# A change to a kernel

A Trainium2 kernel in raw Bass. Each change is traced through the code before it is run; then its result is given, and at the end why.

## The inputs

From the reference program:

~~~python
D_MODEL = 2048
BATCH = 1
SEQ = 256
DEPTH = 1
DEC_BATCH = 8
DEC_SEQ = 16
PAST_LEN = 128
CHUNK = 64
HEAD_DIM = 128
A_HEADS = 8
A_LEFT_CHUNKS = 8
A_WINDOW = A_LEFT_CHUNKS * CHUNK
REL_CLIP = 128
B_HEADS = 8
FOX_QBLOCK = 128
A_WIDTH = A_HEADS * HEAD_DIM
B_WIDTH = B_HEADS * HEAD_DIM
PEER_HEADS = 8
PEER_NKEYS = 128
PEER_EXPERTS = PEER_NKEYS * PEER_NKEYS
PEER_TOPK = 16
PEER_QDIM = 256
PEER_HALF = PEER_QDIM // 2
PEER_TOK_BLOCK = 64
FORGET_BIAS_INIT = 3.0
EPS = 1e-6
IN_SPLITS = (A_WIDTH, A_WIDTH, A_WIDTH, B_WIDTH, B_WIDTH, B_WIDTH, B_HEADS, D_MODEL, D_MODEL)
IN_WIDTH = sum(IN_SPLITS)
ATT_SCALE = HEAD_DIM ** -0.5
kernel_name = "hybrid_stream_chunkband_fox_peer_step"
_drawn_inputs = setup_inputs
def setup_inputs(seed: int = 0) -> dict:
    key = jax.random.key(seed)
    ks = jax.random.split(key, 24)
    nrm = lambda k, shape, scale: jax.random.normal(k, shape, jnp.float32) * scale
    la = min(A_WINDOW, PAST_LEN)
    return {
        "x_prompt": nrm(ks[0], (BATCH, SEQ, D_MODEL), 1.0),
        "x_sample": nrm(ks[1], (DEC_BATCH, DEC_SEQ, D_MODEL), 1.0),
        "cache_a_k": nrm(ks[2], (DEPTH, DEC_BATCH, la, A_HEADS, HEAD_DIM), 1.0),
        "cache_a_v": nrm(ks[3], (DEPTH, DEC_BATCH, la, A_HEADS, HEAD_DIM), 1.0),
        "cache_b_k": nrm(ks[4], (DEPTH, DEC_BATCH, PAST_LEN, B_HEADS, HEAD_DIM), 1.0),
        "cache_b_v": nrm(ks[5], (DEPTH, DEC_BATCH, PAST_LEN, B_HEADS, HEAD_DIM), 1.0),
        "cache_b_lf": jax.nn.log_sigmoid(FORGET_BIAS_INIT + nrm(ks[6], (DEPTH, DEC_BATCH, PAST_LEN, B_HEADS), 1.0)),
        "ln1": 1.0 + nrm(ks[7], (DEPTH, D_MODEL), 0.02),
        "w_in": nrm(ks[8], (DEPTH, D_MODEL, IN_WIDTH), D_MODEL ** -0.5),
        "b_f": FORGET_BIAS_INIT + nrm(ks[9], (DEPTH, B_HEADS), 0.5),
        "qn_a": 1.0 + nrm(ks[10], (DEPTH, HEAD_DIM), 0.02),
        "kn_a": 1.0 + nrm(ks[11], (DEPTH, HEAD_DIM), 0.02),
        "qn_b": 1.0 + nrm(ks[12], (DEPTH, HEAD_DIM), 0.02),
        "kn_b": 1.0 + nrm(ks[13], (DEPTH, HEAD_DIM), 0.02),
        "rel_bias": nrm(ks[14], (DEPTH, A_HEADS, 2 * REL_CLIP + 1), 0.1),
        "w_br_a": nrm(ks[15], (DEPTH, A_WIDTH, D_MODEL), A_WIDTH ** -0.5),
        "w_br_b": nrm(ks[16], (DEPTH, B_WIDTH, D_MODEL), B_WIDTH ** -0.5),
        "w_out": nrm(ks[17], (DEPTH, D_MODEL, D_MODEL), D_MODEL ** -0.5),
        "ln2": 1.0 + nrm(ks[18], (DEPTH, D_MODEL), 0.02),
        "w_pq": nrm(ks[19], (DEPTH, D_MODEL, PEER_HEADS * PEER_QDIM), D_MODEL ** -0.5),
        "sub_keys": nrm(ks[20], (DEPTH, 2, PEER_NKEYS, PEER_HALF), PEER_HALF ** -0.5),
        "peer_u": nrm(ks[21], (DEPTH, PEER_EXPERTS, D_MODEL), D_MODEL ** -0.5),
        "peer_v": nrm(ks[22], (DEPTH, PEER_EXPERTS, D_MODEL), PEER_HEADS ** -0.5),
    }
def setup_inputs(seed=0):
    import zlib
    import numpy as np
    out = dict(_drawn_inputs(seed))
    spreads = {}
    factors = {'ln1': 2.809, 'qn_a': 6.964, 'qn_b': 5.464, 'kn_b': 2.753, 'rel_bias': 3.186, 'ln2': 4.038}
    for name, (base, spread) in spreads.items():
        noise = np.random.default_rng([zlib.crc32(name.encode()), seed]).standard_normal(out[name].shape)
        drawn = base * np.exp(spread * noise) if base else spread * noise
        out[name] = __import__('jax').numpy.asarray(drawn.astype(out[name].dtype))
    for name, factor in factors.items():
        out[name] = (out[name] * factor).astype(out[name].dtype)
    return out
~~~

## The kernel

This version passes the check below. Parts that the changes do not touch are left out, as marked.

~~~python
from contextlib import ExitStack
import concourse.bass as bass
from concourse import mybir
F32 = mybir.dt.float32
U32 = mybir.dt.uint32
ALU = mybir.AluOpType
ACT = mybir.ActivationFunctionType
AX = mybir.AxisListType.X
P = 128
D = 2048
KT = D // P
TT = 3
T = TT * P
CW = 512
HC = CW // P
NCH = D // CW
KP = 4
NP = KT // KP
HEADS = 8
# ... lines 20 to 22 left out
SQ = P // STREAMS
# ... lines 24 to 36 left out
ATT_SCALE = float(P) ** -0.5
# ... lines 38 to 40 left out
CHUNKS = 6 * GROUPS + 5 * NCH
GATES, OUT, PQ = 6 * GROUPS, 6 * GROUPS + 3 * NCH, 6 * GROUPS + 4 * NCH
class Count:
    def __init__(self, sem, by=1):
        self.sem, self.value, self.by = sem, 0, by
# ... lines 46 to 48 left out
class Place:
# ... lines 50 to 56 left out
    def next(self, halves, i):
        steps = []
        for _ in range(halves):
            tau, half = divmod(self.halves + self.in_pass, 2)
            steps.append((tau if i is None else i * PASS_TURNS + tau, half))
            if i is None:
# ... lines 63 to 68 left out
class Front:
    def __init__(self, sem, name, tiles, chunk0, streams):
        self.tiles, self.n, self.tokens, self.chunk0, self.streams = tiles, len(tiles), len(tiles) * P, chunk0, streams
# ... lines 72 to 77 stand in the diff
        self.turned = sem(f"turned_{name}")
        self.placed = sem(f"placed_{name}")
        self.lfb_ready = sem(f"lfb_ready_{name}")
# ... lines 81 to 110 left out
    def after(self, c, s=NP - 1):
# ... lines 112 to 122 left out
def build(nc, a):
    with ExitStack() as ctx:
        def sb(name, shape, dt=F32):
            return ctx.enter_context(nc.sbuf_tensor(name, shape, dt))
        def sem(name):
            return ctx.enter_context(nc.semaphore(name))
        xTr = sb("xTr", [P, KT, 2 * P])
        xTs = sb("xTs", [P, KT, P])
# ... lines 131 to 154 left out
        gains = sb("gains", [P, 4, P])
        ln1s = sb("ln1s", [P, KT])
        bfs = sb("bfs", [P, HEADS])
        wf = sb("wf", [P, KT, HEADS])
        lf = sb("lf", [P, TT, HEADS])
        lfw = sb("lfw", [P, 2, TT, HEADS])
        clf = sb("clf", [P, HEADS, STREAMS])
        subT = sb("subT", [P, 2, P])
        ssq = sb("ssq", [P, 2, TT])
        rstd = sb("rstd", [P, 2, TT])
        nwork = sb("nwork", [P, TT])
# ... lines 166 to 169 left out
        eidx = sb("eidx", [P, TT, SLOTS], U32)
        gates = sb("gates", [P, TT, SLOTS])
# ... lines 172 to 175 left out
        ps = ctx.enter_context(nc.psum_tensor("ps", [P, 8, CW], F32))
# ... lines 177 to 180 left out
        cij = pwork[:, 896:1152].bitcast(U32).rearrange("p (s k) -> p s k", s=2)
        cijf = pwork[:, 1152:1408].rearrange("p (s k) -> p s k", s=2)
        bmax = pwork[:, 1408:1416]
# ... lines 184 to 192 stand in the diff
        biasS_loaded = sem("biasS_loaded")
# ... lines 194 to 206 stand in the diff
        cache_loaded = [sem("ck_loaded"), sem("cv_loaded")]
        best_ready = sem("best_ready")
        gate_exp = sem("gate_exp")
# ... lines 210 to 214 left out
        S = Front(sem, "s", (2,), 0, True)
        R = Front(sem, "r", (0, 1), CHUNKS, False)
        def lay(F, xT, att, y, h, mixed, xn2, prob):
            F.xT, F.h = xT, h
            F.yT = y.rearrange("p (s j n) -> p s j n", s=2, j=HEADS)
# ... lines 220 to 239 left out
        S.junk, R.junk = rows[:, 0, :], work[:, 0:D]
        xTs_flat = xTs[:, :, :].rearrange("p k n -> p (k n)")
        xTr_flat = xTr[:, :, :].rearrange("p k n -> p (k n)")
# ... lines 243 to 245 left out
        ER = Experts(sem, "r", 0, 2 * TURNS, [wflat[:, n, :] for n in range(NP)], [rows[:, n, :] for n in range(4)])
        block = ctx.enter_context(nc.Block())
        @block.sync
        def _(sp):
            def chunk(n, pieces):
                for s, (w, k0, col) in enumerate(pieces):
                    sp.wait_ge(piece_done, NP * n + s + 1)
                    if not isinstance(n, int):
                        sp.sem_inc(sp_turn, 1)
                    src = w[k0 * P:(k0 + KP) * P, bass.ds(col, CW)].rearrange("(k p) c -> p k c", p=P)
                    sp.dma_start(wring[:, s, :, :], src).then_inc(w_loaded[s], 16)
# ... lines 257 to 263 stand in the diff
                    br, g = G // GROUPS, G % GROUPS
                    for c in range(3):
                        chunk(c0 + 3 * G + c, full(a["w_in"], (3 * br + c) * WIDTH + g * CW))
                with sp.Fori(0, NCH) as i:
                    n = i * 3 + (c0 + GATES)
                    chunk(n, full(a["w_in"], GCOL + i * CW))
                    chunk(n + 1, full(a["w_in"], GCOL + D + i * CW))
                    chunk(n + 2, [(a["w_br_a"], 0, i * CW), (a["w_br_a"], KP, i * CW),
                                  (a["w_br_b"], 0, i * CW), (a["w_br_b"], KP, i * CW)])
                sp.wait_ge(F.y_copied, 2 * HEADS)
                sp.wait_ge(F.v_stored, 16 * 2 * GROUPS * F.n)
                sp.dma_start(F.h, a["x"][F.tiles[0] * P:(F.tiles[-1] + 1) * P, :].rearrange("(t p) d -> p t d", p=P)
                             ).then_inc(F.x_again, 16)
                with sp.Fori(0, NCH) as i:
                    chunk(i + (c0 + OUT), full(a["w_out"], i * CW))
                sp.wait_ge(F.mixed, F.n * NCH)
                sp.dma_start(ln2b, a["ln2"].partition_broadcast(P)).then_inc(F.ln2_loaded, 16)
                with sp.Fori(0, NCH) as i:
                    chunk(i + (c0 + PQ), full(a["w_pq"], i * CW))
            sp.wait_ge(ES.v_free, len(ES.vrow) + SLOTS)
            sp.dma_start(a["y"][2 * P:T, :], hs[:, :]).then_inc(y_stored, 16)
            for t in range(2):
                sp.wait_ge(ER.v_free, len(ER.vrow) + SLOTS * (t + 1))
                sp.dma_start(a["y"][t * P:(t + 1) * P, :], R.h[:, t, :]).then_inc(y_stored, 16)
            sp.wait_ge(y_stored, 16 * TT)
        @block.gpsimd
        def _(pool):
            order = Count(made)
            def link(ins):
                order.inc(ins)
                pool.wait_ge(made, order.value)
# ... lines 295 to 297 left out
            for dst, src in ((bfs[:, :], a["b_f"].partition_broadcast(P)),
                             (wf[:, :, :], a["w_f"].rearrange("p (k h) -> p k h", k=KT)),
                             (clf[:, :, :], a["clf"].rearrange("p (h b) -> p h b", h=HEADS)),
                             (subT[:, :, :], a["subT"].rearrange("p (s n) -> p s n", s=2)),
                             (gains[:, 0, :], a["qn_a"].partition_broadcast(P)),
                             (gains[:, 1, :], a["kn_a"].partition_broadcast(P)),
# ... lines 304 to 312 stand in the diff
            link(select(tri[:, :], ALU.is_ge, 0, [[1, P]], -1, 0.0))
            link(pool.memset(stri[:, :], 1.0))
            link(select(stri[:, :], ALU.is_gt, 0, [[-1, P]], 1, 0.0))
            starts, ends = [[-SQ, STREAMS], [0, SQ]], [[SQ, STREAMS], [0, SQ]]
            link(pool.tensor_copy(triB[:, :], tri[:, :]))
            link(select(triB[:, :].rearrange("p (b n) -> p b n", b=STREAMS), ALU.is_ge, 0, starts, 1, 0.0))
            link(pool.tensor_scalar_mul(ntri[:, :], tri[:, :], -1.0))
            link(pool.tensor_scalar_mul(ntriB[:, :], triB[:, :], -1.0))
            link(pool.iota(iota16[:, :], pattern=[[1, TOPK]], base=0, channel_multiplier=0,
                           allow_small_or_imprecise_dtypes=True))
            link(pool.memset(maskC[:, :], 0.0))
            link(select(maskC[:, :], ALU.is_ge, 0, [[-1, P]], 1, MASKED))
            link(pool.tensor_copy(maskO[:, :], maskC[:, :]))
            link(select(maskO[:, :].rearrange("p (b n) -> p b n", b=STREAMS), ALU.is_gt, SQ, ends, -1, MASKED))
            assert order.value == CONSTS
            for w, rel in enumerate(("relC", "relD")):
                pool.dma_start(biasS[:, w, :, :], a[rel].rearrange("p (h n) -> p h n", h=HEADS)
                               ).then_inc(biasS_loaded, 16)
            def load_caches(G):
# ... lines 332 to 334 left out
                for sm, dst, src, used in ((cache_loaded[0], ckT, a[k], S.st_done), (cache_loaded[1], cv, a[w], S.y_done)):
                    if G:
                        pool.wait_ge(used, HC * G)
# ... lines 338 to 343 stand in the diff
            select(own, ALU.is_gt, SQ, [[0, HEADS]] + ends, -1, MASKED).then_inc(masksS_ready, 1)
            for G in range(2 * GROUPS):
                if G:
                    load_caches(G)
                br, cols = "ab"[G // GROUPS], slice((G % GROUPS) * CW, (G % GROUPS + 1) * CW)
                pool.wait_ge(S.head_normed, 2 * G + 2)
# ... lines 350 to 357 stand in the diff
                               ).then_inc(biasR_loaded, 16)
            pool.wait_ge(biasR_loaded, 32)
            select(biasR[:, 1, :, CHUNK:P], ALU.is_ge, -CHUNK, [[0, HEADS], [0, P - CHUNK]], 1,
                   MASKED).then_inc(masksR_ready, 1)
            eflat = eidx[:, :, :].rearrange("p t s -> p (t s)")
            def gather(E, table, row, loaded, free, count, col):
                pool.wait_ge(free, count)
                pool.sem_inc(pool_turn, 1)
                pool.indirect_dma_start(row, None, table[:, :], bass.IndirectOffsetOnAxis(ap=col, axis=0)
                                        ).then_inc(loaded, 16)
            def turn(E, tau, at, first=False):
                if not first:
                    pool.wait_ge(E.u_free, tau * TURN)
                    pool.sem_inc(pool_turn, 1)
# ... lines 372 to 402 left out
            pool.wait_ge(S.k_stored, 16 * 2 * GROUPS)
            pool.wait_ge(R.k_stored, 16 * 2 * GROUPS * 2)
            pool.wait_ge(lf_stored, 16)
        @block.tensor
        def _(pe):
            mm = pe.matmul
            sk = dict(skip_group_check=True)
            pe.sem_inc(piece_done, NP)
            def part(F, n, s, src, k0, bank, kt=KT):
                pe.wait_ge(w_loaded[s], (n + 1) * 16)
                for k in range(KP):
                    for t in range(F.n):
                        last = mm(ps[:, bank + t, :], src[:, k0 + k, t * P:(t + 1) * P], wring[:, s, k, :],
                                  start=(k0 + k == 0), stop=(k0 + k == kt - 1))
                last.then_inc(piece_done, 1)
# ... lines 418 to 420 left out
            def turn_tiles(F, u0, ready, done, read, src):
                for t in range(F.n):
# ... lines 423 to 426 left out
                    for j in range(HC):
                        last = pe.transpose(ps[:, 6 + u % 2, j * P:(j + 1) * P], src(t)[:, j * P:(j + 1) * P],
                                            ident[:, :])
                    last.then_inc(done, 1)
            def group(F, G, fill):
                br, H0, n, c0 = G // GROUPS, HC * G, F.n, F.chunk0
                if G == 0:
                    chunk(F, c0 + 3 * G, F.xT, 0)
                    chunk(F, c0 + 3 * G + 1, F.xT, 2)
                if not F.streams:
# ... lines 437 to 449 stand in the diff
                part(F, c0 + 3 * G + 2, 3, F.xT, 3 * KP, F.v_bank)
                turn_tiles(F, 2 * n * G + n, F.head_normed, F.turned, F.placed, lambda t: normed[:, t, :])
# ... lines 452 to 456 left out
                if F.streams:
# ... lines 458 to 460 left out
                def cached_scores(j):
                    if H0 + j:
                        pe.wait_ge(F.st_copied, H0 + j)
                    out = ps[:, 3, 0:P]
                    if br:
                        mm(out, stri[:, :], clfb[:, j, :, :].rearrange("p b n -> p (b n)"), start=True, stop=True)
                    for b in range(STREAMS):
                        last = mm(out[:, b * SQ:(b + 1) * SQ], ckT[:, j, b, :], q_of(j, 0)[:, b * SQ:(b + 1) * SQ],
                                  start=(not br and b == 0), stop=True, **sk)
                    last.then_inc(F.st_done, 1)
                def scores(j):
# ... lines 472 to 474 left out
                    A = ps[:, 4 + j % 2, :]
# ... lines 476 to 485 left out
                    last = None
                    for m, left, right in extra:
                        last = mm(A[:, m * P:(m + 1) * P], left[:, :], right[:, :], start=False, stop=True, **sk)
                    if F.streams:
                        pe.wait_ge(F.st_copied, H + 1)
                        last = mm(A[:, 0:P], cst[:, j % 2, :], ident[:, :], start=False, stop=True, **sk)
                    elif last is None:
                        last = mm(A[:, 3 * P:3 * P + 1], ident[:, :], ident[:, 0:1], start=False, stop=True, **sk)
                    last.then_inc(F.s_done, 1)
                def turn_probs(j):
# ... lines 496 to 499 left out
                    for m in range(F.blocks):
                        last = pe.transpose(ps[:, 6, m * P:(m + 1) * P], F.prob[:, j % 2, m * P:(m + 1) * P],
                                            ident[:, :])
                    last.then_inc(F.pt_done, 1)
                def values(j):
# ... lines 505 to 508 left out
                    Y = ps[:, 7, :]
# ... lines 510 to 513 left out
                    if F.streams:
                        pe.wait_ge(cache_loaded[1], 16 * (G + 1))
                        mm(Y[:, 0:P], vh(0), pt(1), start=True, stop=True, **sk)
                        for b in range(STREAMS):
                            last = mm(Y[:, b * SQ:(b + 1) * SQ], cv[:, j, b, :], pt(0)[:, b * SQ:(b + 1) * SQ],
                                      start=False, stop=True, **sk)
                    else:
                        mm(Y[:, 0:P], vh(0), pt(0), start=True, stop=True, **sk)
                        mm(Y[:, P:2 * P], vh(0), pt(1), start=False, stop=True, **sk)
                        last = mm(Y[:, P:2 * P], vh(1), pt(2), start=False, stop=True, **sk)
                    last.then_inc(F.y_done, 1)
                def score(j):
                    if F.streams:
# ... lines 527 to 531 left out
                for j in range(HC):
                    turn_probs(j)
                    if j + 2 < HC:
                        if F.streams:
                            cached_scores(j + 2)
                    fill()
                    values(j)
# ... lines 539 to 552 stand in the diff
                for G in range(2 * GROUPS):
                    pieces = iter([(c, s) for c in range(2) for s in range(NP)])
                    def fill():
                        c, s = next(pieces)
                        part(F, c0 + 3 * (G + 1) + c, s, F.xT, KP * s, 2 * c)
                    group(F, G, fill)
                    assert next(pieces, None) is None
                pe.wait_ge(F.y_copied, 2 * HEADS)
                pe.wait_ge(F.pt_copied, 2 * HEADS)
                def gates_and_branches(i, filled=False):
                    g0 = c0 + GATES
                    read = 3 * n * 2 * GROUPS
                    if not filled:
                        pe.wait_ge(F.mix_read, i * (2 * n) + n)
                        chunk(F, i * 3 + g0, F.xT, 0)
# ... lines 568 to 575 left out
                    for t in range(n):
                        pe.wait_ge(F.mixed, i * n + t + 1)
                        pe.wait_ge(F.m_placed, i * n + t + 1)
                        for j in range(HC):
                            last = pe.transpose(ps[:, 6 + t % 2, j * P:(j + 1) * P], stage[:, t, j * P:(j + 1) * P],
                                                ident[:, :])
                        last.then_inc(F.m_turned, 1)
# ... lines 583 to 590 left out
                for t in range(n):
                    pe.wait_ge(F.xn2_ready, t + 1)
                    for q in range(KT // HC):
# ... lines 594 to 596 left out
                        for j in range(HC):
                            last = pe.transpose(ps[:, 6 + c % 2, j * P:(j + 1) * P],
                                                F.xn2[:, t, (q * HC + j) * P:(q * HC + j + 1) * P], ident[:, :])
                        last.then_inc(F.n_turned, 1)
                pe.wait_ge(F.n_placed, n * KT // HC)
                pe.wait_ge(F.h_ready, n * NCH)
                def keys(i):
                    turn_tiles(F, n * i, F.pq_read, F.pq_turned, F.pq_placed, lambda t: stage[:, t, :])
                    for t in range(n):
# ... lines 606 to 609 left out
                        for j in range(HC):
                            last = mm(ps[:, 4 + u % 2, j * P:(j + 1) * P], F.pqT[:, j, t * P:(t + 1) * P],
                                      subT[:, j % 2, :], start=(j == 0), stop=True, **sk)
                        last.then_inc(F.key_done, 1)
# ... lines 614 to 620 left out
            front(S)
            front(R)
        @block.scalar
        def _(act):
            roots = [0]
            def root(v):
                roots[0] += 1
                act.wait_ge(ss_ready, roots[0])
                act.activation(v, v, ACT.Sqrt).then_inc(root_done, 1)
            def expert_gelu(E, tau):
                act.wait_ge(E.u_free, tau * TURN + (TURN + len(E.urow)))
                if not (isinstance(tau, int) and tau == 0):
                    act.wait_ge(E.acts_ready, tau)
# ... lines 634 to 653 stand in the diff
                    return ps[:, bank, :].rearrange("p (j n) -> p j n", j=HC)
                def place(u0, dst, turned, placed):
                    for t in range(n):
# ... lines 657 to 659 left out
                def scale(t):
                    return rstd[:, 0, t0 + t:t0 + t + 1]
                for G in range(2 * GROUPS):
                    H0, br, cols = HC * G, "ab"[G // GROUPS], slice((G % GROUPS) * CW, (G % GROUPS + 1) * CW)
                    for c in range(2):
                        act.wait_ge(piece_done, F.after(3 * G + c))
                        for t in range(n):
# ... lines 667 to 669 left out
                            act.activation(stage[:, t, :], ps[:, 2 * c + t, :], ACT.Copy, scale=scale(t)
                                           ).then_inc(F.proj_read, 1)
                        if c:
                            place(2 * n * G, F.qT, F.turned, F.placed)
# ... lines 674 to 681 stand in the diff
                        act.wait_ge(F.v_stored, 16 * n * G)
                    for t in range(n):
                        act.activation(F.v[:, t, :], ps[:, F.v_bank + t, :], ACT.Copy, scale=scale(t)).then_inc(F.proj_read, 1)
                    place(2 * n * G + n, F.kT, F.turned, F.placed)
                    if not F.streams:
                        act.wait_ge(F.head_normed, 2 * n * (G + 1))
# ... lines 688 to 693 stand in the diff
                        if F.streams:
                            act.wait_ge(F.st_done, H0 + j + 1)
                            act.activation(cst[:, j % 2, :], ps[:, 3, 0:P], ACT.Copy).then_inc(F.st_copied, 1)
                    def exps(j):
                        act.wait_ge(F.max_ready, H0 + j + 1)
                        for w, (m, k) in enumerate(F.segments):
                            x = F.prob[:, j % 2, m * P:(m + k) * P]
                            last = act.activation(x, x, ACT.Exp, bias=nmax[:, j % 2, w:w + 1],
                                                  accum_out=rowsum[:, j % 2, w:w + 1])
                        last.then_inc(F.exp_done, 1)
                    def copy_probs(j):
                        act.wait_ge(F.pt_done, H0 + j + 1)
                        act.activation(F.probT[:, j % 2, :], ps[:, 6, 0:F.blocks * P], ACT.Copy
                                       ).then_inc(F.pt_copied, 1)
                    def copy_y(j):
                        H = H0 + j
                        act.wait_ge(F.y_done, H + 1)
                        act.activation(F.yT[:, H // HEADS, H % HEADS, :], ps[:, 7, 0:F.tokens], ACT.Copy
# ... lines 712 to 716 left out
                    for j in range(HC):
                        copy_probs(j)
                        if j + 2 < HC:
                            copy_cached(j + 2)
                        copy_y(j)
# ... lines 722 to 727 stand in the diff
                        act.wait_ge(F.mix_read, i * (2 * n) + n * (s + 1))
                        for t in range(n):
                            act.activation(F.gate[:, s, t, :], ps[:, 2 * s + t, :], ACT.Sigmoid, scale=scale(t)
# ... lines 731 to 741 left out
                for t in range(n):
                    act.activation(F.junk, F.h[:, t, :], ACT.Square, accum_out=ssq[:, 1, t0 + t:t0 + t + 1]
# ... lines 744 to 767 left out
                for i in range(NCH):
                    act.wait_ge(piece_done, F.after(PQ + i))
                    for t in range(n):
                        if i:
                            act.wait_ge(F.pq_turned, n * (i - 1) + t + 1)
                        act.activation(stage[:, t, :], ps[:, 2 * (i % 2) + t, :], ACT.Copy).then_inc(F.pq_read, 1)
                    keys(i)
                    experts(2)
            def gate_exps(k):
# ... lines 777 to 782 stand in the diff
                for tau, half in streams_place.next(halves, i):
                    if half:
                        expert_gelu(ES, tau)
            streams_place = Place()
            front(R, stream_turns)
# ... lines 788 to 798 left out
        def _(dve):
# ... lines 800 to 804 left out
            def link(ins):
                step(ins)
                settle()
            def root(dst, src, work_, width):
                link(dve.tensor_scalar(src, src, 1.0 / width, EPS, ALU.mult, ALU.add))
                dve.reciprocal(dst, src).then_inc(ss_ready, 1)
                roots.value += 1
                dve.wait_ge(root_done, roots.value)
                link(dve.tensor_tensor(work_, dst, dst, ALU.mult))
                link(dve.tensor_tensor(work_, work_, src, ALU.mult))
                link(dve.tensor_scalar(work_, work_, -0.5, 1.5, ALU.mult, ALU.add))
                link(dve.tensor_tensor(dst, dst, work_, ALU.mult))
# ... lines 817 to 843 stand in the diff
                    br, g, H0 = G // GROUPS, G % GROUPS, HC * G
                    for c in range(2):
                        for t in range(n):
# ... lines 847 to 852 left out
                            elif F is R:
                                dve.wait_ge(S.key_done, NCH)
                            link(dve.tensor_tensor(normed[:, t, :], stage[:, t, :], stage[:, t, :], ALU.mult))
                            link(dve.tensor_reduce(hss[:, t, :], normed[:, t, :].rearrange("p (j n) -> p j n", j=HC),
                                                   AX, ALU.add))
                        root(hrs[:, 0:n, :], hss[:, 0:n, :], hnw[:, 0:n, :], P)
                        for t in range(n):
                            for j in range(HC):
                                blk = slice(j * P, (j + 1) * P)
                                last = dve.scalar_tensor_tensor(normed[:, t, blk], stage[:, t, blk],
# ... lines 863 to 873 stand in the diff
                                last = dve.tensor_copy(F.lfb[:, t, j, :],
                                                       lf[:, t0 + t, h:h + 1].to_broadcast([P, P]))
                            if F.streams:
                                last = dve.tensor_copy(clfb[:, j, :, :],
                                                       clf[:, h, :].unsqueeze(2).to_broadcast([P, STREAMS, SQ]))
                        last.then_inc(F.lfb_ready, 1)
                    elif G == 0:
                        dve.wait_ge(masksS_ready if F.streams else masksR_ready, 1)
                    def bias(j):
# ... lines 883 to 886 left out
                        A, X = ps[:, 4 + j % 2, :], F.prob[:, j % 2, :]
# ... lines 888 to 896 left out
                        elif F.streams:
                            step(dve.tensor_copy(X[:, 0:P], A[:, 0:P]))
                            dve.tensor_tensor(X[:, P:2 * P], A[:, P:2 * P], maskO[:, :], ALU.add).then_inc(F.biased, 1)
# ... lines 900 to 911 left out
                    def norm(j):
                        dve.wait_ge(F.exp_done, H0 + j + 1)
                        X = F.prob[:, j % 2, :]
                        link(dve.reciprocal(rinv[:, j % 2, :n], rowsum[:, j % 2, :n]))
                        for w, (m, k) in enumerate(F.segments):
                            x = X[:, m * P:(m + k) * P]
                            last = dve.tensor_scalar(x, x, rinv[:, j % 2, w:w + 1], None, ALU.mult)
                        last.then_inc(F.p_ready, 1)
                    bias(0)
                    bias(1)
# ... lines 922 to 924 left out
                    bias(2)
                    norm(2)
                    experts(HALVES[G][3])
# ... lines 928 to 933 stand in the diff
                        dve.wait_ge(piece_done, i * (3 * NP) + F.after(GATES + 2, 2 * s + 1))
                        for t in range(n):
                            dve.tensor_tensor(F.gate[:, s, t, :], ps[:, 2 * s + t, :], F.gate[:, s, t, :], ALU.mult
                                              ).then_inc(F.prod_ready, 1)
                    for t in range(n):
                        dve.wait_ge(F.prod_ready, i * (2 * n) + 2 * n)
                        dve.wait_ge(F.m_placed, i * n + t + 1)
                        dve.tensor_tensor(stage[:, t, :], F.gate[:, 0, t, :], F.gate[:, 1, t, :], ALU.add
                                          ).then_inc(F.mixed, 1)
                    dve.sem_inc(F.mix_read, 2 * n)
                    experts(2, i)
                dve.wait_ge(F.x_again, 16)
                for i in range(NCH):
                    dve.wait_ge(piece_done, F.after(OUT + i))
                    for t in range(n):
                        ht = F.h[:, t, i * CW:(i + 1) * CW]
                        dve.tensor_tensor(ht, ps[:, 2 * (i % 2) + t, :], ht, ALU.add).then_inc(F.h_ready, 1)
# ... lines 951 to 954 left out
                for t in range(n):
                    dve.scalar_tensor_tensor(F.xn2[:, t, :], F.h[:, t, :], rstd[:, 1, t0 + t:t0 + t + 1], ln2b,
                                             ALU.mult, ALU.mult).then_inc(F.xn2_ready, 1)
# ... lines 958 to 973 left out
            def pick(F, k, cand_at, onehot_at):
# ... lines 975 to 996 left out
                def places():
                    link(dve.tensor_copy(bmax[:, :], best[:, :, 0]))
                    dve.tensor_tensor(best, best, bmax[:, :].unsqueeze(2).to_broadcast([P, PH, TOPK]),
                                      ALU.subtract).then_inc(best_ready, 1)
# ... lines 1001 to 1016 left out
                def finish():
# ... lines 1018 to 1023 left out
                    dve.tensor_tensor(best, best, bsum[:, :].unsqueeze(2).to_broadcast([P, PH, TOPK]),
                                      ALU.mult).then_inc(picked, 1)
# ... lines 1026 to 1033 left out
            def expert_acts(E, tau):
                dve.wait_ge(E.gelu_done, tau)
                dve.wait_ge(E.v_free, tau * TURN + (len(E.vrow) - TURN))
                dve.tensor_tensor(acts[:, :], gelu[:, :], gflat[:, bass.ds(tau * TURN + (E.first - TURN), TURN)],
                                  ALU.mult).then_inc(E.acts_ready, 1)
                dve.wait_ge(E.acts_ready, tau)
            def add_row(E, tau, s, h):
# ... lines 1041 to 1043 left out
                dve.scalar_tensor_tensor(h, E.vrow[s], acts[:, s:s + 1], h, ALU.mult, ALU.add).then_inc(E.v_free, 1)
            def expert_turn(E, tau, xn, h, first=False, slots=range(TURN)):
# ... lines 1046 to 1048 left out
                for s in slots:
                    u, per = s % NU, TURN // NU
                    dve.wait_ge(E.u_loaded[u], tau * (16 * per) + 16 * (s // NU + 1))
                    dve.scalar_tensor_tensor(E.urow[u], E.urow[u], 1.0, xn, ALU.mult, ALU.mult,
                                             accum_out=dots[:, s:s + 1]).then_inc(E.u_free, 1)
                    if not first:
                        add_row(E, tau, s, h)
            def last_rows(E, tau, h):
# ... lines 1057 to 1062 stand in the diff
                if k < 2 * NCH and k % 2 == 0:
                    dve.wait_ge(S.key_read, k // 2 + 1)
                stage_()
            dve.sem_inc(ES.u_free, len(ES.urow))
            dve.sem_inc(ES.v_free, len(ES.vrow))
            streams_place = Place()
            def stream_turns(halves, i=None):
                for tau, half in streams_place.next(halves, i):
                    expert_turn(ES, tau, S.xn2[:, 0, :], S.h[:, 0, :], first=streams_place.first(tau),
                                slots=range(half * TURN // 2, (half + 1) * TURN // 2))
            front(R, stream_turns)
            dve.wait_ge(R.key_read, 2 * NCH)
            first, second = xTr_flat[:, 0:D], xTr_flat[:, D:2 * D]
            stages = pick(R, 1, first, second)
# ... lines 1077 to 1081 left out
            dve.sem_inc(ER.u_free, len(ER.urow))
            last_rows(ES, TURNS, S.h[:, 0, :])
            dve.sem_inc(ER.v_free, len(ER.vrow))
# ... lines 1085 to 1093 left out
            for s in range(TURN):
                dve.wait_ge(ER.u_loaded[s], 16 * (TURNS + 1))
                dve.scalar_tensor_tensor(ER.urow[s], ER.urow[s], 1.0, R.xn2[:, 1, :], ALU.mult, ALU.mult,
                                         accum_out=dots[:, s:s + 1]).then_inc(ER.u_free, 1)
# ... lines 1098 to 1101 left out
def kernel(x_prompt, x_sample, cache_a_k, cache_a_v, cache_b_k, cache_b_v, cache_b_lf, ln1, w_in, b_f,
# ... lines 1103 to 1150 left out
    S = TT * P - P
# ... lines 1152 to 1160 left out
~~~

## The check

Each version is built for the chip and then run in the instruction-level simulator with its race detector on. The run must end, and the outputs must be finite and agree with the reference within bounds. A version can fail by a data race, a semaphore race, a deadlock, NaN or inf, wrong values, a read of memory that it has not written, or a refusal by the build. The simulator fills memory that was never written with NaN and refuses most reads of bytes that still belong to an earlier tile. The race detector takes semaphore waits and drains, with what follows from them, as order. Queue order serves between TensorE's matmuls and transposes, except in the row-tile case below; on another engine it does not order a compute instruction's write after an earlier compute instruction's read, whatever the distance. It also counts as data races, when nothing orders them, two engines on one PSUM bank and 32-partition quadrant, reads included; two matmuls from different row tiles of one tiling mode into one bank and quadrant; and two Pool instructions in which different Q7 cores both read or both write the same 16 partitions, the cores being counted from each operand's start partition. A wait on an engine's compute instruction covers its earlier compute instructions. Most reads of SBUF or PSUM bytes last written under another tensor's name are refused, padding included.

## Change 1, to the kernel above

~~~diff
--- before.py
+++ after.py
@@ -72,6 +72,16 @@
         self.v_bank = 1 if streams else 0
         self.blocks = 2 if streams else 3
         self.segments = [(0, 2)] if streams else [(0, 1), (1, 2)]
+        self.own = slice(tiles[0], tiles[-1] + 1)
+        self.x_loaded = sem(f"x_loaded_{name}")
+        self.xT_loaded = sem(f"xT_loaded_{name}")
+        self.x_squared = sem(f"x_squared_{name}")
+        self.rstd_ready = sem(f"rstd_ready_{name}")
+        self.f_done = sem(f"f_done_{name}")
+        self.z_each = sem(f"z_each_{name}")
+        self.z_ready = sem(f"z_ready_{name}")
+        self.z_steps = sem(f"z_steps_{name}")
+        self.lf_ready = sem(f"lf_ready_{name}")
         self.xT_scaled = sem(f"xT_scaled_{name}")
         self.proj_read = sem(f"proj_read_{name}")
         self.head_normed = sem(f"head_normed_{name}")
@@ -184,9 +194,6 @@
         bsum = pwork[:, 1416:1424]
         w_loaded = [sem(f"w_loaded{s}") for s in range(NP)]
         piece_done = sem("piece_done")
-        x_loaded = sem("x_loaded")
-        xTs_loaded = sem("xTs_loaded")
-        xTr_loaded = sem("xTr_loaded")
         small_loaded = sem("small_loaded")
         ln1_loaded = sem("ln1_loaded")
         made = sem("made")
@@ -194,13 +201,6 @@
         biasR_loaded = sem("biasR_loaded")
         masksS_ready = sem("masksS_ready")
         masksR_ready = sem("masksR_ready")
-        x_squared = sem("x_squared")
-        rstd_ready = sem("rstd_ready")
-        f_done = sem("f_done")
-        z_each = sem("z_each")
-        z_ready = sem("z_ready")
-        z_steps = sem("z_steps")
-        lf_ready = sem("lf_ready")
         lf_stored = sem("lf_stored")
         ss_ready = sem("ss_ready")
         root_done = sem("root_done")
@@ -257,7 +257,7 @@
             def full(w, col):
                 return [(w, KP * s, col) for s in range(NP)]
             sp.dma_start(ln1s[:, :], a["ln1"]).then_inc(ln1_loaded, 16)
-            sp.dma_start(xTs[:, :, :], a["xTs"].rearrange("p (k n) -> p k n", k=KT)).then_inc(xTs_loaded, 16)
+            sp.dma_start(xTs[:, :, :], a["xTs"].rearrange("p (k n) -> p k n", k=KT)).then_inc(S.xT_loaded, 16)
             for F in (S, R):
                 c0 = F.chunk0
                 for G in range(2 * GROUPS):
@@ -304,9 +304,7 @@
                              (gains[:, 2, :], a["qn_b"].partition_broadcast(P)),
                              (gains[:, 3, :], a["kn_b"].partition_broadcast(P))):
                 pool.dma_start(dst, src).then_inc(small_loaded, 16)
-            pool.dma_start(S.h, a["x"][2 * P:T, :].rearrange("(t p) d -> p t d", p=P)).then_inc(x_loaded, 16)
-            pool.dma_start(R.h, a["x"][0:2 * P, :].rearrange("(t p) d -> p t d", p=P)).then_inc(x_loaded, 16)
-            pool.dma_start(xTr[:, :, :], a["xTr"].rearrange("p (k n) -> p k n", k=KT)).then_inc(xTr_loaded, 16)
+            pool.dma_start(S.h, a["x"][2 * P:T, :].rearrange("(t p) d -> p t d", p=P)).then_inc(S.x_loaded, 16)
             link(pool.memset(ident[:, :], 0.0))
             link(select(ident[:, :], ALU.not_equal, 0, [[-1, P]], 1, 1.0))
             link(pool.memset(tri[:, :], 1.0))
@@ -338,6 +336,8 @@
                     pool.dma_start(dst, src[:, lo:lo + half].rearrange("p (j b n) -> p j b n", j=HC, b=STREAMS)
                                    ).then_inc(sm, 16)
             load_caches(0)
+            pool.dma_start(R.h, a["x"][0:2 * P, :].rearrange("(t p) d -> p t d", p=P)).then_inc(R.x_loaded, 16)
+            pool.dma_start(xTr[:, :, :], a["xTr"].rearrange("p (k n) -> p k n", k=KT)).then_inc(R.xT_loaded, 16)
             pool.wait_ge(biasS_loaded, 32)
             own = biasS[:, 1, :, :].rearrange("p h (b n) -> p h b n", b=STREAMS)
             link(select(own, ALU.is_ge, 0, [[0, HEADS]] + starts, 1, MASKED))
@@ -350,8 +350,6 @@
                 pool.dma_start(a[f"k_{br}"][2 * P:T, cols], normed[:, 0, :]).then_inc(S.k_stored, 16)
                 pool.wait_ge(S.proj_read, 3 * G + 3)
                 pool.dma_start(a[f"v_{br}"][2 * P:T, cols], S.v[:, 0, :]).then_inc(S.v_stored, 16)
-            pool.wait_ge(lf_ready, 1)
-            pool.dma_start(a["lf"].rearrange("(t p) h -> p t h", p=P), lf[:, :, :]).then_inc(lf_stored, 16)
             pool.wait_ge(S.h_ready, NCH)
             for w, rel in enumerate(("relL", "relD")):
                 pool.dma_start(biasR[:, w, :, :], a[rel].rearrange("p (h n) -> p h n", h=HEADS)
@@ -437,13 +435,13 @@
                     pe.wait_ge(F.proj_read, 3 * n * G + n)
                 part(F, c0 + 3 * G + 2, 0, F.xT, 0, F.v_bank)
                 part(F, c0 + 3 * G + 2, 1, F.xT, KP, F.v_bank)
-                if F.streams and G == 0:
-                    forget_gate()
+                if G == 0:
+                    forget_gate(F)
                 if G:
                     pe.wait_ge(F.pt_copied, H0)
                     pe.wait_ge(F.y_copied, H0)
                 else:
-                    pe.wait_ge(z_ready, 1)
+                    pe.wait_ge(F.z_ready, 1)
                     pe.wait_ge(made, CONSTS)
                 turn_tiles(F, 2 * n * G, F.head_normed, F.turned, F.placed, lambda t: normed[:, t, :])
                 part(F, c0 + 3 * G + 2, 2, F.xT, 2 * KP, F.v_bank)
@@ -539,14 +537,13 @@
                     if j + 2 < HC:
                         scores(j + 2)
                         fill()
-            def forget_gate():
-                pe.wait_ge(R.xT_scaled, 1)
-                for t in range(TT):
-                    src = xTr[:, :, t * P:(t + 1) * P] if t < 2 else xTs[:, :, :]
+            def forget_gate(F):
+                for t in range(F.n):
+                    col = (F.tiles[0] + t) * HEADS
                     for k in range(KT):
-                        last = mm(ps[:, 7, t * HEADS:(t + 1) * HEADS], src[:, k, :], wf[:, k, :],
+                        last = mm(ps[:, 7, col:col + HEADS], F.xT[:, k, t * P:(t + 1) * P], wf[:, k, :],
                                   start=(k == 0), stop=(k == KT - 1))
-                last.then_inc(f_done, 1)
+                last.then_inc(F.f_done, 1)
             def front(F):
                 n, c0 = F.n, F.chunk0
                 pe.wait_ge(F.xT_scaled, 1)
@@ -634,20 +631,22 @@
                 act.activation(gelu[:, :], dots[:, :], ACT.Gelu).then_inc(E.gelu_done, 1)
             act.sem_inc(S.m_placed, S.n)
             act.sem_inc(R.m_placed, R.n)
-            act.wait_ge(x_loaded, 32)
-            for t in range(TT):
-                src = R.h[:, t, :] if t < 2 else S.h[:, 0, :]
-                act.activation(S.junk, src, ACT.Square, accum_out=ssq[:, 0, t:t + 1]).then_inc(x_squared, 1)
-                act.wait_ge(x_squared, t + 1)
-            root(rstd[:, 0, :])
-            act.wait_ge(rstd_ready, 1)
-            def log_sigmoid():
-                act.wait_ge(z_ready, 1)
-                act.activation(lfw[:, 1, :, :], lfw[:, 0, :, :], ACT.Abs).then_inc(z_steps, 1)
-                act.wait_ge(z_steps, 1)
-                act.activation(lfw[:, 1, :, :], lfw[:, 1, :, :], ACT.Exp, scale=-1.0).then_inc(z_steps, 1)
-                act.wait_ge(z_steps, 2)
-                act.activation(lfw[:, 1, :, :], lfw[:, 1, :, :], ACT.Ln, bias=1.0).then_inc(z_steps, 1)
+            def prepare(F):
+                act.wait_ge(F.x_loaded, 16)
+                for t in range(F.n):
+                    act.activation(S.junk, F.h[:, t, :], ACT.Square,
+                                   accum_out=ssq[:, 0, F.tiles[t]:F.tiles[t] + 1]).then_inc(F.x_squared, 1)
+                    act.wait_ge(F.x_squared, t + 1)
+                root(rstd[:, 0, F.own])
+                act.wait_ge(F.rstd_ready, 1)
+            def log_sigmoid(F):
+                z, w = lfw[:, 0, F.own, :], lfw[:, 1, F.own, :]
+                act.wait_ge(F.z_ready, 1)
+                act.activation(w, z, ACT.Abs).then_inc(F.z_steps, 1)
+                act.wait_ge(F.z_steps, 1)
+                act.activation(w, w, ACT.Exp, scale=-1.0).then_inc(F.z_steps, 1)
+                act.wait_ge(F.z_steps, 2)
+                act.activation(w, w, ACT.Ln, bias=1.0).then_inc(F.z_steps, 1)
             def front(F, experts):
                 n, t0 = F.n, F.tiles[0]
                 def blocks(bank):
@@ -674,8 +673,8 @@
                         if G and c == 0:
                             experts(HALVES[G - 1][4])
                         root(hrs[:, 0:n, :])
-                        if F is S and G == 0 and c == 0:
-                            log_sigmoid()
+                        if G == 0 and c == 0:
+                            log_sigmoid(F)
                         experts(HALVES[G][c])
                     act.wait_ge(piece_done, F.after(3 * G + 2))
                     if G:
@@ -688,6 +687,11 @@
                         act.wait_ge(F.proj_read, 3 * n * (G + 1))
                         for t in range(n):
                             rows_ = slice((t0 + t) * P, (t0 + t + 1) * P)
+                            if G == 1 and t == 0:
+                                act.wait_ge(S.lf_ready, 1)
+                                act.wait_ge(R.lf_ready, 1)
+                                act.dma_start(a["lf"].rearrange("(t p) h -> p t h", p=P), lf[:, :, :]
+                                              ).then_inc(lf_stored, 16)
                             act.dma_start(a[f"k_{br}"][rows_, cols], normed[:, t, :]).then_inc(F.k_stored, 16)
                             act.dma_start(a[f"v_{br}"][rows_, cols], F.v[:, t, :]).then_inc(F.v_stored, 16)
                     def copy_cached(j):
@@ -722,6 +726,8 @@
                         if j + 2 < HC:
                             experts(HALVES[G][2 + j])
                             exps(j + 2)
+                    if F is S and G == 0:
+                        prepare(R)
                 with act.Fori(0, NCH) as i:
                     for s in range(2):
                         act.wait_ge(piece_done, i * (3 * NP) + F.after(GATES + s))
@@ -777,6 +783,7 @@
                 t = (2, 0, 1)[k]
                 act.wait_ge(best_ready, k + 1)
                 act.activation(gates[:, t, :], gates[:, t, :], ACT.Exp).then_inc(gate_exp, 1)
+            prepare(S)
             front(S, lambda *_: None)
             gate_exps(0)
             def stream_turns(halves, i=None):
@@ -817,27 +824,28 @@
             dve.sem_inc(S.mix_read, 2 * S.n)
             dve.sem_inc(R.mix_read, 2 * R.n)
             dve.wait_ge(ln1_loaded, 16)
-            for F, loaded in ((S, xTs_loaded), (R, xTr_loaded)):
-                dve.wait_ge(loaded, 16)
+            def prepare(F):
+                dve.wait_ge(F.xT_loaded, 16)
                 for k in range(KT):
                     last = dve.tensor_scalar(F.xT[:, k, :], F.xT[:, k, :], ln1s[:, k:k + 1], None, ALU.mult)
                 last.then_inc(F.xT_scaled, 1)
-            dve.wait_ge(small_loaded, 16 * 8)
-            for c in (0, 2):
-                link(dve.tensor_scalar(gains[:, c, :], gains[:, c, :], ATT_SCALE, None, ALU.mult))
-            dve.wait_ge(x_squared, TT)
-            root(rstd[:, 0, :], ssq[:, 0, :], nwork[:, :], D)
-            dve.sem_inc(rstd_ready, 1)
-            def forget_gate():
-                dve.wait_ge(f_done, 1)
-                for t in range(TT):
+                if F is S:
+                    dve.wait_ge(small_loaded, 16 * 8)
+                    for c in (0, 2):
+                        link(dve.tensor_scalar(gains[:, c, :], gains[:, c, :], ATT_SCALE, None, ALU.mult))
+                dve.wait_ge(F.x_squared, F.n)
+                root(rstd[:, 0, F.own], ssq[:, 0, F.own], nwork[:, F.own], D)
+                dve.sem_inc(F.rstd_ready, 1)
+            def forget_gate(F):
+                dve.wait_ge(F.f_done, 1)
+                for t in F.tiles:
                     dve.scalar_tensor_tensor(lfw[:, 0, t, :], ps[:, 7, t * HEADS:(t + 1) * HEADS],
-                                             rstd[:, 0, t:t + 1], bfs[:, :], ALU.mult, ALU.add).then_inc(z_each, 1)
-                dve.wait_ge(z_each, TT)
-                dve.sem_inc(z_ready, 1)
-                dve.wait_ge(z_steps, 3)
-                dve.scalar_tensor_tensor(lf[:, :, :], lfw[:, 0, :, :], 0.0, lfw[:, 1, :, :], ALU.min,
-                                         ALU.subtract).then_inc(lf_ready, 1)
+                                             rstd[:, 0, t:t + 1], bfs[:, :], ALU.mult, ALU.add).then_inc(F.z_each, 1)
+                dve.wait_ge(F.z_each, F.n)
+                dve.sem_inc(F.z_ready, 1)
+                dve.wait_ge(F.z_steps, 3)
+                dve.scalar_tensor_tensor(lf[:, F.own, :], lfw[:, 0, F.own, :], 0.0, lfw[:, 1, F.own, :], ALU.min,
+                                         ALU.subtract).then_inc(F.lf_ready, 1)
             def front(F, experts):
                 n, t0 = F.n, F.tiles[0]
                 for G in range(2 * GROUPS):
@@ -863,11 +871,11 @@
                                                                 hrs[:, t, j:j + 1], gains[:, 2 * br + c, :],
                                                                 ALU.mult, ALU.mult)
                             last.then_inc(F.head_normed, 1)
-                        if F is S and G == 0 and c == 0:
-                            forget_gate()
+                        if G == 0 and c == 0:
+                            forget_gate(F)
                         experts(HALVES[G][c])
                     if br:
-                        dve.wait_ge(lf_ready, 1)
+                        dve.wait_ge(F.lf_ready, 1)
                         for j in range(HC):
                             h = HC * g + j
                             for t in range(n):
@@ -928,6 +936,8 @@
                     bias(3)
                     norm(3)
                     experts(HALVES[G][4])
+                    if F is S and G == 0:
+                        prepare(R)
                 with dve.Fori(0, NCH) as i:
                     experts(2, i)
                     for s in range(2):
@@ -1057,6 +1067,7 @@
                 expert_acts(E, tau)
                 for s in range(TURN):
                     add_row(E, tau, s, h)
+            prepare(S)
             front(S, lambda *_: None)
             dve.wait_ge(made, CONSTS)
             for k, stage_ in enumerate(pick(S, 0, xTs_flat, rows[:, 0, :])):
~~~

### Trace

1. Hunks in order.
- Front: nine semaphores per front, plus `own` (S: 2..3, R: 0..2). The shared ones go: 10 out, 18 in.
- SP: `xTs` now increments `S.xT_loaded`.
- Pool start: `S.h` load increments `S.x_loaded`; the `R.h` and `xTr` loads leave this place.
- Pool after `load_caches(0)`: those two loads, on `R.x_loaded` and `R.xT_loaded`.
- Pool later: the `lf` store and its wait are removed.
- PE: `forget_gate(F)` runs in each front at G == 0, in bank 7, columns `col:col+8` (S: 16..24; R: 0..8, 8..16); the wait on `R.xT_scaled` goes.
- ACT: `prepare(F)`, `log_sigmoid(F)`; the `lf` store moves to R's G == 1, t == 0; `prepare(R)` follows S's G == 0.
- DVE: `prepare(F)`, `forget_gate(F)`, `F.lf_ready`; `prepare(R)` follows S's G == 0.

2. Do the shared root counters still pair? ACT runs prepare(S), S G0 c0, c1, prepare(R), S G1. DVE runs prepare(S), the same two, prepare(R) after `experts(HALVES[G][4])`, then G1. Both count 1, 2, 3, 4, 5 with matching tensors. `root(rstd[:, 0, F.own])` on ACT meets `root(rstd[:, 0, F.own], ...)` on DVE. The pairs hold.

3. Could prepare(R) hang? ACT needs `R.x_loaded` 16, a Pool DMA issued without a wait on S's progress in the printed lines. DVE needs `R.xT_loaded` 16, likewise, then `R.x_squared` 2. ACT reaches its two squares after `copy_y(3)`, which needs PE `values(3)` and DVE `norm(3)`; DVE has issued that before its own prepare(R). ACT then waits for `ss_ready`, raised by DVE, and `R.rstd_ready`. No cycle appears.

4. Forget gate counts. S: f_done 1, z_each 1, z_ready 1, z_steps 3, lf_ready 1. R: z_each 2, the rest the same. DVE's wait `F.z_each, F.n` matches. ACT enters `log_sigmoid(F)` after its c == 0 root, when DVE normalises and runs `forget_gate(F)`. PE has issued f_done before its `F.z_ready` wait. This closes for both fronts.

5. Bank 7 for R. Before R's front, S's `keys` transposed through `ps[:, 6 + u % 2]`, read by ACT. The wait in `keys` before its matmuls is in the omitted lines 606 to 609. In R, PE writes bank 7, DVE reads after `F.f_done`, and PE next writes it by `turn_tiles` after `F.z_ready`. Inside R the order is visible; the handover from S rests on omitted lines and supports no finding.

6. What did the removed `pe.wait_ge(R.xT_scaled, 1)` carry? `forget_gate` reads `F.xT` and `wf[:, k, :]`. For S, `xTs` is covered by `pe.wait_ge(F.xT_scaled, 1)` at front entry. `wf` is written by a Pool DMA: `(wf[:, :, :], a["w_f"]...)` with `.then_inc(small_loaded, 16)`. The printed wait on it is DVE's `dve.wait_ge(small_loaded, 16 * 8)`.

7. Does S.xT_scaled follow that DVE wait? In prepare(S) the order is `wait_ge(F.xT_loaded, 16)`, sixteen scalings, `last.then_inc(F.xT_scaled, 1)`, and only then `dve.wait_ge(small_loaded, 16 * 8)`. So the increment that PE meets precedes the wait. `xTs` and `ln1s` arrive by SP's queue, which has no tie to Pool's `wf` DMA.

8. Other waits of PE before the S gate: `part` waits `w_loaded[s]` for chunks 0, 1 and the first two pieces of chunk 2. At piece (n=2, s=1) that is 48. Those weights come from SP, which waits only for `piece_done`, raised by PE itself. The `proj_read` wait is under `if not F.streams`, so S skips it; `F.z_ready` and `made` come after `forget_gate(F)`. None reaches `small_loaded`.

9. How was `wf` covered in the old code? There PE waited for `R.xT_scaled`, raised after DVE saw `xTr_loaded`; `xTr` was issued from Pool behind the eight small loads, on one queue. That gave a path through a later DMA of the same Pool queue. The Trainium skill's DMA page says that completion is not FIFO and that the completion semaphore is the ordering a kernel author has, so on silicon even that path was thin. The passing check, however, suggests either that path counted or a wait exists in the omitted lines 614 to 620, just before `front(S)`. The remaining printed lines of PE's start contain none. With the change the path through `xTr` is gone for S: `xTr` is loaded later and not waited for by PE before S's gate.

10. Would real timing matter? PE has first done ten pieces, so `wf` has probably landed and the values are probably right. The detector, however, wants a semaphore path between the Pool DMA's write and the PE read.

11. R's gate is different: R's front comes after S, in which PE has waited on DVE's `head_normed` through `turn_tiles` or its successors, and DVE was past `small_loaded` by then. `wf` is ordered there.

12. The `lf` store: ACT waits `S.lf_ready` and `R.lf_ready`, both raised during their G == 0, before R's G == 1. All three slices of `lf` are written: S slice 2, R slices 0..2. Pool's final `lf_stored` 16 matches one store.

13. `R.h`, `S.junk`: ACT now writes `rows[:, 0, :]` and reads `R.h` after S's G0. Whether S's attention buffers lie in either depends on lines 220 to 239, which are omitted; no finding is taken from it.

14. Forecast. The first fault expected is the PE read of `wf` in `forget_gate(S)` against Pool's load, with no printed wait linking them: a data race on every schedule. The doubt is an unseen wait in the omitted lines before `front(S)`. Counters, deadlock and the late `lf` store look sound.

Verdict before the run: it fails with a data race (chance of passing: 29 in 100).

### Result

The version failed with a data race.

~~~text
RaceCondition: Single-core race (core 0)
READ(wf) without proper synchronization with prior op WRITE(wf) that updates small_loaded to 32, but this READ only waited on small_loaded >= 0. The prior op is SDMA packets on SWDGE queue 0 (qPoolDynamic) engines 0,1,2,3,4,5,6,7,8,9,10,11,12,13,14,15 (#1 on engine 0).
Prior Instruction I-696 :  PL DMACopy out=[dt.float32@wf_set:[[128, 128], [1, 128]]] in=[dt.float32@in_w_f_set:[[128, 128], [1, 128]]] queue=qPoolDynamic mode=Copy oob_is_err=True cce_op=AluOpType.bypass single_packet=False ant_dge_precooked=False  update:S[small_loaded]+=16
Current Instruction I-1988 :  PE Matmult out=[dt.float32@ps_set+3600:[[4096, 128], [1, 8]]] in=[dt.float32@wf_set:[[128, 128], [1, 8]], dt.float32@xTs_set:[[2048, 128], [1, 128]]] start_tensor_calc=True stop_tensor_calc=False tile_size=(128, 128) tile_position=(0, 0) 
~~~

## Trying a fix

Steps 6 to 10 found it: I-1988 is the S gate's matmul and I-696 the `wf` load, second of eight, hence 32. PE must itself wait for `small_loaded` 128, inside `forget_gate`; moving DVE's wait ahead of `xT_scaled` would hold the whole front.

~~~diff
--- before.py
+++ after.py
@@ -539,4 +539,5 @@
                         fill()
             def forget_gate(F):
+                pe.wait_ge(small_loaded, 16 * 8)
                 for t in range(F.n):
                     col = (F.tiles[0] + t) * HEADS
~~~

Eight loads raise `small_loaded` to exactly 128, so the wait covers every `wf` packet and no later increment can disturb it. Pool issues these loads before anything that depends on PE, so no deadlock should arise; in R's front the wait is already met. The remaining risk is a fault hidden behind this one, above all `prepare(R)` writing `rows[:, 0, :]` or reading `R.h` amid S's buffers, whose layout is partly left out. Chance of passing: 80 in 100.

The patched version passed the check.

The run confirms that the added wait closes the race and that the check finds no fault behind it; the patched version was not run on a chip. It cures the fault. It gives up only the gate's freedom to start before all eight small loads land, because they share one semaphore. In R's front the wait is already met. That Pool issues these loads ahead of anything depending on PE leans on left-out lines 295 to 297.

## Why change 1 failed

The rule is that, with no drain between, a reader needs a wait that reaches the producing DMA's completion; the code and the message show it, and the Trainium skill's DMA page says that only the full count means that the data has landed. Before the change, the full `xTr_loaded` count behind `R.xT_scaled` likely gave that order, since `xTr` followed `wf` on Pool's queue.

On a chip. The same unordered read is there, and it may use a `wf` that has not arrived. Ten weight pieces before it make that improbable; not run.

The trace in hindsight. Steps 6 to 8 decided it, and they hold. One step is false in part. Step 9 says "so on silicon even that path was thin". The DMA page says that each engine's increment is strongly ordered after all earlier writes from that engine, and that all 16 engines post on a software-generated DMA; the message puts `wf` on engines 0 to 15. The full `xTr_loaded` count therefore covered `wf`.

Recounted and sound: 10 semaphores out, 18 in; 48; ten pieces; roots 1 to 5. The result settles the doubt in steps 9 and 14 about an unseen wait: none helped. Steps 5 and 13 rested on left-out lines; the patched version passed, so the check found no fault there. The trace named no second fault, and none appeared.

To carry over. When a change splits a shared preparation and drops a wait, list every buffer that wait covered indirectly, here `wf` through a later DMA of the same Pool queue, and see that each is still covered by a wait, kept or added, that its load's completion reaches.
